# A change to a kernel

A Trainium2 kernel in Tile. Each change is traced through the code before it is run; then its result is given, and at the end why.

## The inputs

From the reference program:

~~~python
D_MODEL = 1024
BATCH = 1
SEQ = 256
DEPTH = 2
A_PAIRS = ((128, 1), (512, 4), (2048, 16))
A_GROUPS = len(A_PAIRS)
A_HEADS = 4
A_HEAD_DIM = 128
A_GROUP_WIDTH = A_HEADS * A_HEAD_DIM
A_QKV_WIDTH = A_GROUPS * A_GROUP_WIDTH
A_OUT = A_GROUP_WIDTH
A_BLOCK = 128
ROPE_THETA = 500000.0
ROT_DIM = A_HEAD_DIM // 4
B_HEAD_DIM = 128
B_HEADS = D_MODEL // B_HEAD_DIM
B_WIDTH = B_HEADS * B_HEAD_DIM
CONV_K = 4
CHUNK = 64
IN_WIDTHS = (A_QKV_WIDTH, A_QKV_WIDTH, A_QKV_WIDTH,
             3 * B_WIDTH,
             B_WIDTH,
             B_HEADS,
             B_HEADS,
             D_MODEL, D_MODEL)
N_IN = int(sum(IN_WIDTHS))
IN_SPLITS = [int(s) for s in np.cumsum(IN_WIDTHS)[:-1]]
D_FF = 2816
N_EXPERTS = 8
TOP_K = 2
D_EXPERT = 3584
N_DENSE = (DEPTH + 1) // 2
N_MOE = DEPTH // 2
DN_ALPHA = (2 * DEPTH) ** 0.25
DN_BETA = (8 * DEPTH) ** -0.25
LN_EPS = 1e-5
RMS_EPS = 1e-6
kernel_name = "hybrid_dilated_attn_gated_deltanet_moe_deepnorm"
~~~

The reference program's inputs, by name, type and shape:

~~~text
x: float32 [1, 256, 1024]
positions: int32 [1, 256]
w_in: float32 [2, 1024, 10768]
conv_w: float32 [2, 4, 3072]
a_log: float32 [2, 8]
dt_bias: float32 [2, 8]
dn_norm_w: float32 [2, 128]
w_branch_a: float32 [2, 512, 1024]
w_branch_b: float32 [2, 1024, 1024]
w_out: float32 [2, 1024, 1024]
ln1_g: float32 [2, 1024]
ln1_b: float32 [2, 1024]
ffn_w_gate: float32 [1, 1024, 2816]
ffn_w_up: float32 [1, 1024, 2816]
ffn_w_down: float32 [1, 2816, 1024]
router_w: float32 [1, 1024, 8]
moe_w_gate: float32 [1, 8, 1024, 3584]
moe_w_up: float32 [1, 8, 1024, 3584]
moe_w_down: float32 [1, 8, 3584, 1024]
ln2_g: float32 [2, 1024]
ln2_b: float32 [2, 1024]
~~~

## The kernel

This version passes the check below. Parts that the changes do not touch are left out, as marked.

~~~python
import math
from contextlib import ExitStack
import numpy as np
import concourse.bass as bass
import concourse.tile as tile
from concourse import mybir
F32 = mybir.dt.float32
F32R = mybir.dt.float32r
BF16 = mybir.dt.bfloat16
I32 = mybir.dt.int32
U32 = mybir.dt.uint32
AF = mybir.ActivationFunctionType
OP = mybir.AluOpType
AX = mybir.AxisListType
PSUM = bass.MemoryType.PSUM
P = 128
D = 1024
S = 256
DEPTH = 2
ALPHA = (2 * DEPTH) ** 0.25
LN_EPS = 1e-5
RMS_EPS = 1e-6
D_FF = 2816
NE = 8
D_EXP = 3584
NEG = -1.0e30
C_QB, C_Z, C_BA, C_GA, C_GB = 4608, 7680, 8704, 8720, 9744
INV_FREQ = (500000.0 ** (-np.arange(0, 32, 2, dtype=np.float64) / 32)).astype(np.float32)
def f32(ap):
    return ap.bitcast(F32)
def hlf(tiles):
    def f(k, t):
        x = tiles[k // 2][:, k % 2]
        return x[:, t * P:(t + 1) * P], x[:, S + t * P:S + (t + 1) * P]
    return f
class Stream:
    def __init__(self, k, raw, spl):
        self.k, self.raw_cap, self.spl_cap = k, raw, spl
        self.subs = []
        self.key = {}
        self.raw = {}
        self.split = {}
        self.n_dma = 0
        self.n_split = 0
        self.retired = 0
        self.done_subs = set()
    def caps(self, raw, spl):
        self.raw_cap, self.spl_cap = raw, spl
    def add(self, key, src, kb, n):
        first = len(self.subs)
        for h in range(0, kb, 2):
            self.subs.append((src[:, h:h + 2], n))
        self.key[key] = list(range(first, len(self.subs)))
    def dma_to(self, i):
        while self.n_dma <= min(i, len(self.subs) - 1):
            src, n = self.subs[self.n_dma]
            t = self.k.k4([P, 2, 512], name="raw")
            self.k.nc.sync.dma_start(t[:, :, :n], src)
            self.raw[self.n_dma] = t
            self.n_dma += 1
    def advance(self, need=0):
        nc = self.k.nc
        top = min(max(self.retired + self.spl_cap - 1, need), len(self.subs) - 1)
        while self.n_split <= top:
            i = self.n_split
            n = self.subs[i][1]
            self.dma_to(i)
            raw = self.raw.pop(i)
            hi = self.k.k4([P, 2, 512], F32R, name="whi")
            lo = self.k.k4([P, 2, 512], F32R, name="wlo")
            self.k.last_act = nc.scalar.copy(hi[:, :, :n], raw[:, :, :n])
            self.k.last_dve = nc.vector.tensor_tensor(lo[:, :, :n], raw[:, :, :n], f32(hi)[:, :, :n], op=OP.subtract)
            self.split[i] = (hi, lo, 2, n)
            self.n_split += 1
            self.dma_to(self.n_split + self.raw_cap - 1)
        self.dma_to(self.n_split + self.raw_cap - 1)
    def use(self, s):
        self.advance(s)
        return self.split[s]
    def retire(self, s):
        self.done_subs.add(s)
        del self.split[s]
        while self.retired in self.done_subs:
            self.done_subs.discard(self.retired)
            self.retired += 1
class Kern:
    def __init__(self, tc, A, out, dbg=None, stop=None):
        self.tc, self.nc, self.A, self.out = tc, tc.nc, A, out
        self.dbg = dbg or {}
        self.stop = stop
        self.chains = []
        self.fronts = []
        self.flags = set()
        self.unit = 0
    def add_chain(self, gen, name, gap=2, front=False):
        c = [gen, name, -100, gap]
        if front:
            self.fronts.append(c)
        else:
            self.chains.append(c)
    def step_chain(self, c):
        try:
            r = next(c[0])
        except StopIteration:
            (self.fronts if c in self.fronts else self.chains).remove(c)
            self.flags.add(c[1])
            return True
        if r is not None:
            return False
        c[2] = self.unit
        return True
# ... lines 112 to 124 left out
    def finish(self, names):
        guard = 0
        while not all(n in self.flags for n in names):
            self.unit += 1
            for c in list(self.fronts) + list(self.chains):
                self.step_chain(c)
            guard += 1
            assert guard < 10000, (names, [c[1] for c in self.chains])
    def run(self, gen, n=3):
        for _ in gen:
            self.tick(n)
    def k4(self, shape, dt=F32, name="k4"):
        return self.sp.tile(shape, dt, name=name, tag="k4", bufs=self.n4)
    def k2(self, shape, dt=F32, name="k2"):
        return self.sp.tile(shape, dt, name=name, tag="k2", bufs=self.n2)
    def xa(self, shape, name):
        return self.mp.tile(shape, F32, name=name, tag="xa", bufs=2)
    def acc(self, name="acc"):
        return self.pp.tile([P, 512], F32, name=name, tag="acc", bufs=4)
    def bg(self, name="bg"):
        return self.pp.tile([P, 512], F32, name=name, tag="bg", bufs=4)
    def small(self, shape, name, bufs=1, dt=F32):
        return self.mp.tile(shape, dt, name=name, tag=name, bufs=bufs)
    def dump(self, key, ap):
        if key in self.dbg:
            self.nc.gpsimd.dma_start(self.dbg[key], ap)
    def transpose_hl(self, src_blocks, dst, k0, t):
        nc = self.nc
        n = len(src_blocks)
        ps = self.bg("tp")
        for j, b in enumerate(src_blocks):
            nc.tensor.transpose(ps[:, j * P:(j + 1) * P], b, self.ident)
        for j in range(0, n, 2):
            v = ps[:, j * P:(j + 2) * P].rearrange("p (k c) -> p k c", c=P)
            d = dst[(k0 + j) // 2]
            hi = d[:, :, t * P:(t + 1) * P]
            self.last_act = nc.scalar.copy(hi, v)
            self.last_dve = nc.vector.tensor_tensor(d[:, :, S + t * P:S + (t + 1) * P], v, f32(hi), op=OP.subtract)
    def hl(self, kb, name):
        return [self.k4([P, 2, 512], F32R, name=name) for _ in range(kb // 2)]
    def constants(self):
        nc, A = self.nc, self.A
        cp = self.cp
        jp = cp.tile([P, S], I32, name="jp")
        nc.gpsimd.iota(jp, pattern=[[1, S]], base=0, channel_multiplier=-1)
        self.ident = cp.tile([P, P], F32, name="ident")
        nc.vector.tensor_scalar(self.ident, jp[:, :P], 0.0, None, op0=OP.is_equal)
        self.ones = cp.tile([P, P], F32, name="ones")
        nc.vector.memset(self.ones, 1.0)
        self.jp = jp
    def constants2(self):
        nc = self.nc
        cp = self.cp
        jp = self.jp
        self.triU = cp.tile([P, P], F32, name="triU")
        nc.vector.tensor_scalar(self.triU, jp[:, :P], 0.0, None, op0=OP.is_ge)
        self.triS = cp.tile([P, P], F32, name="triS")
        nc.vector.tensor_scalar(self.triS, jp[:, :P], 0.0, None, op0=OP.is_gt)
        self.mbD = cp.tile([P, P], F32, name="mbD")
        nc.vector.tensor_scalar(self.mbD, jp[:, :P], 0.0, NEG, op0=OP.is_lt, op1=OP.mult)
        self.mhalf = cp.tile([P, 16], F32, name="mhalf")
        nc.vector.memset(self.mhalf, -0.5)
    def masks(self):
        nc = self.nc
        cp = self.cp
        di = cp.tile([P, S], I32, name="di")
        nc.gpsimd.iota(di, pattern=[[-1, S]], base=P, channel_multiplier=1)
        self.amask = []
        ok = self.k2([P, 2, S], F32, name="mk_ok")
        mi = self.k2([P, S], I32, name="mk_i")
        for g, dil in enumerate((1, 4, 16)):
            m = cp.tile([P, S], BF16, name=f"am{g}")
            nc.vector.tensor_scalar(ok[:, 0], di, 0.0, None, op0=OP.is_lt)
            if dil == 1:
                nc.vector.tensor_scalar(ok[:, 1], di, 128.0, None, op0=OP.is_gt)
            else:
                nc.vector.tensor_scalar(mi, di, dil - 1, None, op0=OP.bitwise_and)
                nc.vector.tensor_scalar(ok[:, 1], mi, 0.0, None, op0=OP.is_gt)
            nc.vector.tensor_tensor(ok[:, 0], ok[:, 0], ok[:, 1], op=OP.add)
            nc.vector.tensor_scalar(m, ok[:, 0], 0.0, NEG, op0=OP.is_gt, op1=OP.mult)
            self.amask.append(m)
            yield
        pi = self.k2([P, 2, P], I32, name="mk_p")
        nc.gpsimd.iota(pi[:, 0], pattern=[[0, P]], base=0, channel_multiplier=1)
        nc.gpsimd.iota(pi[:, 1], pattern=[[1, P]], base=0, channel_multiplier=0)
        sh = self.k2([P, 2, P], I32, name="mk_s")
        od = self.k2([P, P], I32, name="mk_o")
        df = self.k2([P, 2, P], F32, name="mk_d")
        self.lmask = []
        for lv in range(7):
            if lv:
                nc.vector.tensor_scalar(sh, pi, lv, None, op0=OP.logical_shift_right)
            else:
                nc.vector.tensor_copy(sh, pi)
            a, b = (1, 0) if lv == 0 else (0, 1)
            nc.vector.tensor_scalar(od, sh[:, a], 1, None, op0=OP.bitwise_and)
            nc.vector.tensor_tensor(df[:, 0], sh[:, a], sh[:, b], op=OP.subtract)
            nc.vector.tensor_scalar(df[:, 0], df[:, 0], 1.0, -1.0 if lv == 0 else 1.0, op0=OP.is_equal, op1=OP.mult)
            nc.vector.tensor_copy(df[:, 1], od)
            m = cp.tile([P, P], BF16, name=f"lm{lv}")
            nc.vector.tensor_tensor(m, df[:, 0], df[:, 1], op=OP.mult)
            self.lmask.append(m)
            yield
    def rope_tables(self):
        nc, A = self.nc, self.A
        pos = self.pos
        posf = self.k2([P, 2], F32, name="posf")
        nc.vector.tensor_copy(posf, pos)
        ang = self.k2([P, 2, 2, 16], F32, name="ang")
        for i in range(16):
            nc.gpsimd.memset(ang[:, :, :, i], float(INV_FREQ[i]))
        nc.vector.tensor_tensor(ang, ang, posf[:, :, None, None].to_broadcast([P, 2, 2, 16]), op=OP.mult)
        kf = self.k2([P, 2, 2, 16], F32, name="kf")
        big = float(1.5 * 2 ** 23)
        nc.vector.tensor_scalar(kf[:, :, 0], ang[:, :, 0], float(1 / (2 * math.pi)), 0.25, op0=OP.mult, op1=OP.add)
        nc.vector.tensor_scalar(kf[:, :, 1], ang[:, :, 1], float(1 / (2 * math.pi)), None, op0=OP.mult)
        nc.vector.tensor_scalar(kf, kf, big, None, op0=OP.add)
        nc.vector.tensor_scalar(kf, kf, -big, None, op0=OP.add)
        c1 = 6.28125
        r1 = 2 * math.pi - c1
        c2 = float(np.float32(math.floor(r1 * 2 ** 21) / 2 ** 21))
        c3 = float(np.float32(r1 - c2))
        for c in (c1, c2, c3):
            nc.vector.scalar_tensor_tensor(ang, kf, -c, ang, op0=OP.mult, op1=OP.add)
        nc.vector.tensor_scalar(ang[:, :, 0], ang[:, :, 0], float(math.pi / 2), None, op0=OP.add)
        lim = float(np.nextafter(np.float32(math.pi), np.float32(0)))
        nc.vector.tensor_scalar(ang, ang, lim, -lim, op0=OP.min, op1=OP.max)
        cs = self.cp.tile([P, 2, 2, 16], F32, name="cossin")
        nc.scalar.activation(cs, ang, AF.Sin)
        self.cos2 = self.cp.tile([P, 2, 2, 16], F32, name="cos2")
        self.sin2 = self.cp.tile([P, 2, 2, 16], F32, name="sin2")
        for j in range(2):
            nc.vector.tensor_copy(self.cos2[:, :, j], cs[:, :, 0])
        nc.vector.tensor_scalar(self.sin2[:, :, 0], cs[:, :, 1], -1.0, None, op0=OP.mult)
        nc.vector.tensor_copy(self.sin2[:, :, 1], cs[:, :, 1])
    def start_up(self):
        with self.tc.issue_after(self.last_act.ins), self.tc.issue_after(self.last_dve.ins):
            self.prep_layer_small(self.L)
        yield
        with self.tc.issue_after(self.last_act.ins), self.tc.issue_after(self.last_dve.ins):
            self.rope_tables()
        for _ in self.masks():
            yield
    def w_in(self, l, c0, n, kg):
        return self.A["w_in"][l, kg * 512:(kg + 1) * 512, c0:c0 + n].rearrange("(k p) n -> p k n", p=P)
    def plan(self):
        W, A = self.W, self.A
        def sq(w, r0, kb, c0, n):
            return w[r0 * P:(r0 + kb) * P, c0:c0 + n].rearrange("(k p) n -> p k n", p=P)
        for l in range(DEPTH):
            wi = A["w_in"][l]
            for kg in range(2):
                W.add(("at", l, 0, 0, kg), sq(wi, 4 * kg, 4, 0, 512), 4, 512)
            for half in range(2):
                for part in range(3):
                    for kg in range(2):
                        W.add(("qb", l, half, part, kg), sq(wi, 4 * kg, 4, C_QB + part * 1024 + half * 512, 512), 4, 512)
            for g in range(3):
                for part in range(1 if g == 0 else 0, 3):
                    for kg in range(2):
                        W.add(("at", l, g, part, kg), sq(wi, 4 * kg, 4, part * 1536 + g * 512, 512), 4, 512)
                for nm, c0 in ((("z", C_Z),), (), (("ga", C_GA), ("gb", C_GB)))[g]:
                    for f in range(2):
                        for kg in range(2):
                            W.add((nm, l, f, kg), sq(wi, 4 * kg, 4, c0 + f * 512, 512), 4, 512)
            for f in range(2):
                W.add(("ba", l, f, 0), sq(A["w_branch_a"][l], 0, 4, f * 512, 512), 4, 512)
                for kg in range(2):
                    W.add(("bb", l, f, kg), sq(A["w_branch_b"][l], 4 * kg, 4, f * 512, 512), 4, 512)
            for kg in range(2):
                for f in range(2):
                    W.add(("wo", l, f, kg), sq(A["w_out"][l], 4 * kg, 4, f * 512, 512), 4, 512)
            if l % 2 == 0:
                for c in range(6):
                    n = min(512, D_FF - c * 512)
                    for nm, w in (("fg", A["ffn_w_gate"][0]), ("fu", A["ffn_w_up"][0])):
                        for kg in range(2):
                            W.add((nm, c, kg), sq(w, 4 * kg, 4, c * 512, n), 4, n)
                for kg in range(6):
                    kb = min(4, 22 - kg * 4)
                    for f in range(2):
                        W.add(("fd", kg, f), sq(A["ffn_w_down"][0], 4 * kg, kb, f * 512, 512), kb, 512)
            else:
                prev = None
                for e in range(NE):
                    for c in range(7):
                        for nm, w in (("mg", A["moe_w_gate"][0, e]), ("mu", A["moe_w_up"][0, e])):
                            for kg in range(2):
                                W.add((nm, e, c, kg), sq(w, 4 * kg, 4, c * 512, 512), 4, 512)
                        if prev:
                            for f in range(2):
                                W.add(("md",) + prev + (f,), sq(A["moe_w_down"][0, prev[0]], 4 * prev[1], 4, f * 512, 512), 4, 512)
                        prev = (e, c)
                for f in range(2):
                    W.add(("md",) + prev + (f,), sq(A["moe_w_down"][0, prev[0]], 4 * prev[1], 4, f * 512, 512), 4, 512)
    def gemm(self, keys, accs, x, first=True, last=True, tiles=(0, 1)):
        nc, W = self.nc, self.W
        subs = [(s, k0) for key, k0 in keys for k0, s in zip(range(k0, 99, 2), W.key[key])]
        for i, (s, k0) in enumerate(subs):
            hi, lo, kb, n = W.use(s)
            for kk in range(kb):
                st = first and i == 0 and kk == 0
                en = last and i == len(subs) - 1 and kk == kb - 1
                for t in tiles:
                    xh, xl = x(k0 + kk, t)
                    o = accs[t][:, :n]
                    nc.tensor.matmul(o, lhsT=xh, rhs=hi[:, kk, :n], start=st, stop=False)
                    nc.tensor.matmul(o, lhsT=xh, rhs=lo[:, kk, :n], start=False, stop=False)
                    nc.tensor.matmul(o, lhsT=xl, rhs=hi[:, kk, :n], start=False, stop=en)
                if kk == kb - 1:
                    W.retire(s)
                yield
    def gemm_hold(self, groups, accs, x, first=True):
        nc, W = self.nc, self.W
        subs = [[(s, k) for key, k0 in g for k, s in zip(range(k0, 99, 2), W.key[key])] for g in groups]
        order = sorted((s, j, k) for j, g in enumerate(subs) for s, k in g)
        for t in range(2):
            for s, j, k0 in order:
                hi, lo, kb, n = W.use(s)
                for kk in range(kb):
                    st = first and (s, k0) == subs[j][0] and kk == 0
                    en = (s, k0) == subs[j][-1] and kk == kb - 1
                    xh, xl = x(k0 + kk, t)
                    o = accs[t][j][:, :n]
                    nc.tensor.matmul(o, lhsT=xh, rhs=hi[:, kk, :n], start=st, stop=False)
                    nc.tensor.matmul(o, lhsT=xh, rhs=lo[:, kk, :n], start=False, stop=False)
                    nc.tensor.matmul(o, lhsT=xl, rhs=hi[:, kk, :n], start=False, stop=en)
                if t == 1:
                    W.retire(s)
                yield
            yield t
    def hold(self, groups, accs, x, done, first=True):
        for r in self.gemm_hold(groups, accs, x, first):
            if r is None:
                self.tick()
            else:
                done(r)
    def load_layer_small(self, l, q):
        nc, A = self.nc, self.A
        L = {}
        w16 = self.small([P, 8, 16], "w16", 1)
        q.dma_start(w16, A["w_in"][l, :, C_BA:C_BA + 16].rearrange("(k p) n -> p k n", p=P))
        wh = self.small([P, 8, 16], "w16h", 1, F32R)
        wl = self.small([P, 8, 16], "w16l", 1, F32R)
        cw = self.k2([96, P], F32, name="cwraw")
        q.dma_start(cw, A["conv_w"][l].rearrange("j (b p) -> (j b) p", p=P))
        al = self.small([P, 2, 8], "alog", 1)
        def bc(v, n):
            return bass.AP(tensor=v.tensor, offset=v.offset, ap=[[0, P], [1, n]])
        q.dma_start(al[:, 0], bc(A["a_log"][l], 8))
        q.dma_start(al[:, 1], bc(A["dt_bias"][l], 8))
        nw = self.small([P, P], "nw", 1)
        q.dma_start(nw, bc(A["dn_norm_w"][l], P))
        L.update(w16=w16, wh=wh, wl=wl, cw=cw, al=al, nw=nw)
        return L
    def prep_layer_small(self, L):
        nc = self.nc
        nc.scalar.copy(L["wh"], L["w16"])
        nc.vector.tensor_tensor(L["wl"], L["w16"], f32(L["wh"]), op=OP.subtract)
        ps = self.bg("cwT")
        nc.tensor.transpose(ps[:, :96], L["cw"], self.ident[:96, :96])
        L["cwT"] = self.small([P, 96], "cwT", 1)
        nc.scalar.copy(L["cwT"], ps[:, :96])
        nc.scalar.activation(L["al"][:, 0], L["al"][:, 0], AF.Exp)
    def narrow(self, wh, wl, n, name):
        nc = self.nc
        ps = self.bg(name)
        for k in range(8):
            xk = self.xhl[k // 2][:, k % 2]
            nc.tensor.matmul(ps[:n, :S], lhsT=wh[:, k], rhs=xk[:, :S], start=(k == 0), stop=False)
            nc.tensor.matmul(ps[:n, :S], lhsT=wh[:, k], rhs=xk[:, S:], start=False, stop=False)
            nc.tensor.matmul(ps[:n, :S], lhsT=wl[:, k], rhs=xk[:, :S], start=False, stop=(k == 7))
        r = self.k2([n, S], name=name + "r")
        nc.vector.tensor_copy(r, ps[:n, :S])
        ps = self.bg(name)
        for t in range(2):
            nc.tensor.transpose(ps[:, t * n:(t + 1) * n], r[:, t * P:(t + 1) * P], self.ident[:n, :n])
        o = self.small([P, 2, n], name, 1)
        nc.vector.tensor_copy(o, ps[:, :2 * n].rearrange("p (t c) -> p t c", t=2))
        return o
    def beta_decay(self, L):
        nc = self.nc
        yield from self.wait(("start",))
        ba = self.narrow(L["wh"], L["wl"], 16, "ba")
        yield
        beta = self.small([P, 2, 8], "beta", 1)
        nc.scalar.activation(beta, ba[:, :, :8], AF.Tanh, scale=0.5)
        nc.vector.tensor_scalar(beta, beta, 0.5, 0.5, op0=OP.mult, op1=OP.add)
        x = self.small([P, 2, 8], "sp_x", 1)
# ... lines 414 to 437 left out
        G = self.small([P, 2, 8], "G", 1)
# ... lines 439 to 447 left out
    def qb_gemm(self, l, half, part, L):
# ... lines 449 to 451 left out
        for s, k0 in subs:
            hi, lo, kb, n = W.use(s)
            for kk in range(2):
                k = k0 + kk
                for b in range(4):
                    o = a[b // 2][:, (b % 2) * S:(b % 2 + 1) * S]
                    w = slice(b * P, (b + 1) * P)
                    nc.tensor.matmul(o, lhsT=hi[:, kk, w], rhs=self.xhl[k // 2][:, k % 2, :S],
                                     start=(k == 0 and b % 2 == 0), stop=False,
                                     skip_group_check=True)
                    nc.tensor.matmul(o, lhsT=hi[:, kk, w], rhs=self.xhl[k // 2][:, k % 2, S:], start=False, stop=False,
                                     skip_group_check=True)
                    nc.tensor.matmul(o, lhsT=lo[:, kk, w], rhs=self.xhl[k // 2][:, k % 2, :S], start=False, stop=(k == 7),
                                     skip_group_check=True)
                if kk == 1:
                    W.retire(s)
                yield
# ... lines 469 to 472 left out
        for b in range(4):
            cv = cvs[:, b, 1:]
            self.add_chain(self.conv(L, half, part, b, cv), ("conv", l, half, part, b), 1, front=True)
        yield
    def conv(self, L, half, part, b, cv):
# ... lines 478 to 480 left out
        y = self.mp.tile([P, S], F32, name="cy", tag="cy", bufs=3)
        th = self.mp.tile([P, S], F32, name="cth", tag="cth", bufs=3)
# ... lines 483 to 487 left out
        if part == 2:
            dst = L["vT", half][:, b]
            nc.vector.scalar_tensor_tensor(dst, th, 1.0, y, op0=OP.add, op1=OP.mult)
        else:
            for c in range(2):
                nc.vector.scalar_tensor_tensor(L["kq", half, c][:, b, 1 - part], th[:, c * P:(c + 1) * P], 1.0,
                                               y[:, c * P:(c + 1) * P], op0=OP.add, op1=OP.mult)
    def wait(self, *names):
        while not all(n in self.flags for n in names):
            yield "wait"
    def stats(self, l, L, half):
        nc = self.nc
        yield from self.wait(*[("conv", l, half, p, b) for p in range(2) for b in range(4)], ("bd", l))
        H = [P, 4, P]
# ... lines 502 to 531 left out
    def delta(self, l, L, half, c):
# ... lines 533 to 538 left out
        H = [P, 4, P]
# ... lines 540 to 566 left out
        LT = self.k2(H, name="LT")
        AT = self.k2(H, name="AT")
# ... lines 569 to 581 left out
        E = self.k2(H, name="E")
# ... lines 583 to 609 left out
        if c == 0:
            kt = L["kt", half]
            nc.vector.tensor_tensor(kt, kt, bcs(sc[:, 3, 0]), op=OP.mult)
            yield
        else:
            yield from self.wait(("S", l, half))
            Sst = L["S", half]
# ... lines 617 to 640 left out
        for h in range(4):
            o = ps[:, h * P:(h + 1) * P]
            nc.tensor.matmul(o, lhsT=AT[:, h], rhs=vw[:, h], start=True, stop=(c == 0))
            if c == 1:
                nc.tensor.matmul(o, lhsT=qE[:, h], rhs=Sst[:, h], start=False, stop=True)
        ot = self.k2(H, name="ot")
        nc.scalar.copy(ot, v4(ps))
# ... lines 648 to 663 left out
        yield
        if c == 0 or ("bT", l, half) not in L:
            if ("bT", l, half) not in L:
                L["bT", l, half] = True
                self.bT[half] = self.hl(4, "bT")
        self.transpose_hl([zw[:, (half * 4 + h) * P:(half * 4 + h + 1) * P] for h in range(4)], self.bT[half], 0, c)
    def at_gemm(self, l, g, part, L):
        nc = self.nc
        a = [self.acc("at0"), self.acc("at1")]
        x = self.k4([P, 2, 512], name="qkv"[part] + "n")
        keys = [(("at", l, g, part, kg), 4 * kg) for kg in range(2)]
        if (g, part) == (0, 0):
            for r in self.gemm_hold([keys], {t: [a[t]] for t in range(2)}, hlf(self.xhl)):
                if r is not None:
                    nc.scalar.copy(x[:, r], a[r])
                yield
        else:
            yield from self.gemm(keys, a, hlf(self.xhl))
            for t in range(2):
                nc.scalar.copy(x[:, t], a[t])
        L["at", g, part] = x
        if part < 2:
            self.add_chain(self.rope(x, L, l, g, part), ("rope", l, g, part), 2)
        else:
            self.flags.add(("v", l, g))
        if part == 0:
            self.add_chain(self.attention(l, L, g), ("attn", l, g), 2)
        yield
    def rope(self, x, L, l, g, part):
# ... lines 693 to 695 left out
        for t in range(2):
            xr = x[:, t].rearrange("p (h d) -> p h d", h=4)[:, :, :32].rearrange("p h (j i) -> p h j i", j=2)
            a = self.mp.tile(A4, F32, name="ra", tag="ra", bufs=2)
            b = self.mp.tile(A4, F32, name="rb", tag="rb", bufs=2)
# ... lines 700 to 714 left out
    def attention(self, l, L, g):
# ... lines 716 to 721 left out
        O = self.k4([P, 2, 512], name="O")
        nm = self.small([P, 4], "nm", 3)
        pr = []
        for t in range(2):
            K = P * (t + 1)
            s = self.k4([P, 4, K], name="sc") if t else self.k2([P, 4, K], name="sc")
            mask = self.amask[g][:, S - K:]
            per = 512 // K
# ... lines 730 to 767 left out
    def combine(self, l, L):
        nc = self.nc
        M = self.small([P, 2, 4], "cM", 1)
# ... lines 771 to 785 left out
        H = [P, 4, P]
# ... lines 787 to 799 left out
    def nat(self, keys, x):
        a = [self.acc("n0"), self.acc("n1")]
        yield from self.gemm(keys, a, x)
        return a
    def z_gemm(self, l, f, L):
        nc = self.nc
        a = yield from self.nat([(("z", l, f, kg), 4 * kg) for kg in range(2)], hlf(self.xhl))
        for t in range(2):
            if f == 0:
# ... lines 809 to 817 left out
    def gate_gemm(self, l, nm, f, L):
        nc = self.nc
        a = yield from self.nat([((nm, l, f, kg), 4 * kg) for kg in range(2)], hlf(self.xhl))
        for t in range(2):
            if f == 0:
                L[nm, t] = self.k4([P, D], name=nm)
            nc.scalar.activation(L[nm, t][:, f * 512:(f + 1) * 512], a[t], AF.Tanh, scale=0.5)
        yield
    def branch(self, l, f, L):
        nc = self.nc
        fs = slice(f * 512, (f + 1) * 512)
        aa = yield from self.nat([(("ba", l, f, 0), 0)], hlf(self.aT))
        for t in range(2):
            ga = L["ga", t][:, fs]
            nc.vector.scalar_tensor_tensor(ga, ga, 1.0, aa[t], op0=OP.add, op1=OP.mult)
        yield
        ab = [self.acc("b0"), self.acc("b1")]
        keys = [(("bb", l, f, kg), 4 * kg) for kg in range(2)]
        yield from self.gemm(keys, ab, hlf(self.bT[0] + self.bT[1]))
        for t in range(2):
            ga, gb = L["ga", t][:, fs], L["gb", t][:, fs]
            nc.vector.scalar_tensor_tensor(gb, gb, 1.0, ab[t], op0=OP.add, op1=OP.mult)
            nc.vector.tensor_tensor(ga, ga, gb, op=OP.add)
            self.add_chain(self.merge_t(L, f, t), ("mrg", l, f, t), 1, front=True)
        yield
    def merge_t(self, L, f, t):
        yield "later"
        if t == 0:
            self.mT += self.hl(4, "mT")
        self.transpose_hl([L["ga", t][:, (f * 4 + k) * P:(f * 4 + k + 1) * P] for k in range(4)], self.mT, f * 4, t)
    def layer_norm(self, t, eps, g, b, dst, halves=2):
        nc = self.nc
        x = self.x[t]
        st = self.small([P, 2, 6], "bnst", 2)
        for h in range(2):
            nc.vector.bn_stats(st[:, h], x[:, h * 512:(h + 1) * 512])
        mv = self.small([P, 4], "bnmv", 2)
        nc.vector.bn_aggr(mv[:, 0:2], st)
        nc.vector.tensor_scalar(mv[:, 2:3], mv[:, 1:2], eps, None, op0=OP.add)
        nc.gpsimd.tensor_tensor(mv[:, 3:4], mv[:, 2:3], self.mhalf[:, 0:1], op=OP.pow)
        for h in range(2):
            s = slice(h * 512, (h + 1) * 512)
            nc.vector.scalar_tensor_tensor(x[:, s], x[:, s], mv[:, 0:1], g[:, s], op0=OP.subtract, op1=OP.mult)
            nc.vector.scalar_tensor_tensor(x[:, s], x[:, s], mv[:, 3:4], b[:, s], op0=OP.mult, op1=OP.add)
            if dst is not None:
                self.transpose_hl([x[:, (h * 4 + k) * P:(h * 4 + k + 1) * P] for k in range(4)], dst, h * 4, t)
    def ln_params(self, which, l):
        nc = self.nc
        out = []
        for s in "gb":
            t = self.k4([P, D], name="ln" + s)
            v = self.A[f"ln{which}_{s}"][l]
            nc.gpsimd.dma_start(t, bass.AP(tensor=v.tensor, offset=v.offset, ap=[[0, P], [1, D]]))
            out.append(t)
        return out
    def layer(self, l):
        nc = self.nc
        L = self.L
        if l:
            self.prep_layer_small(L)
        for half in range(2):
            for c in range(2):
                L["kq", half, c] = self.k4([P, 4, 2, P], name="kq")
        self.run(self.at_gemm(l, 0, 0, L))
        if l == 0:
            self.add_chain(self.start_up(), ("start",), 2)
        self.W.caps(*self.CAP_MID)
        self.add_chain(self.beta_decay(L), ("bd", l), 2)
        for half in range(2):
            L["vT", half] = self.k4([P, 4, S], name="vT")
            for part in range(3):
                self.run(self.qb_gemm(l, half, part, L))
            self.add_chain(self.stats(l, L, half), ("stats", l, half), 2)
            for c in range(2):
                self.add_chain(self.delta(l, L, half, c), ("delta", l, half, c), 2)
        for g in range(3):
            for part in range(1 if g == 0 else 0, 3):
                self.run(self.at_gemm(l, g, part, L))
            if g == 0:
                for f in range(2):
                    self.run(self.z_gemm(l, f, L))
        for nm in ("ga", "gb"):
            for f in range(2):
                self.run(self.gate_gemm(l, nm, f, L))
        self.finish([("attn", l, 2)])
        self.finish([("delta", l, h, c) for h in range(2) for c in range(2)])
        for t in range(2):
            self.dump(f"yb{l}_{t}", L["zw", t])
            self.dump(f"ya{l}_{t}", L["O", 0][:, t])
        self.mT = []
        for f in range(2):
            self.run(self.branch(l, f, L))
        g1, b1 = self.ln_params(1, l)
        self.x = self.load_x(l)
        self.W.caps(*self.CAP_WO)
        wa = {t: [self.acc("wo"), self.acc("wo")] for t in range(2)}
        self.finish([("mrg", l, f, t) for f in range(2) for t in range(2)])
        def done(t):
            for f in range(2):
                xs = self.x[t][:, f * 512:(f + 1) * 512]
                nc.vector.scalar_tensor_tensor(xs, xs, 2.0 * ALPHA, wa[t][f], op0=OP.mult, op1=OP.add)
            self.layer_norm(t, 4 * LN_EPS, g1, b1, self.xhl)
            self.dump(f"x1_{l}_{t}", self.x[t])
        self.hold([[(("wo", l, f, kg), 4 * kg) for kg in range(2)] for f in range(2)], wa, hlf(self.mT), done)
    def ffn(self):
        nc = self.nc
        if True:
            self.L = self.load_layer_small(1, nc.gpsimd)
        hT = []
        xk = hlf(self.xhl)
        for c in range(6):
            n = min(512, D_FF - 512 * c)
            kb = n // P
            ht = self.hl(kb, "hT")
            hT += ht
            kg_ = [[((nm, c, kg), 4 * kg) for kg in range(2)] for nm in ("fg", "fu")]
            gs = [self.k2([P, 512], name="fgs") for _ in range(2)]
            def up(t, au):
                nc.vector.tensor_tensor(gs[t][:, :n], gs[t][:, :n], au[:, :n], op=OP.mult)
                self.add_chain(self.ffn_t(gs[t], ht, t), ("ffn", c, t), 1, front=True)
            if c == 0:
                a = {t: [self.acc("fg"), self.acc("fu")] for t in range(2)}
                def done(t):
                    nc.scalar.activation(gs[t][:, :n], a[t][0][:, :n], AF.Silu)
                    up(t, a[t][1])
                self.hold(kg_, a, xk, done)
                self.W.caps(*self.CAP_FFN)
            else:
                ag = [self.acc("fg0"), self.acc("fg1")]
                self.run(self.gemm(kg_[0], ag, xk))
# ... lines 948 to 956 left out
        for kg in range(4):
            self.finish([("ffn", kg, t) for t in range(2)])
            for f in range(2):
                self.run(self.gemm([(("fd", kg, f), 4 * kg)], {t: acc[t][f] for t in range(2)}, hk, first=(kg == 0),
                                   last=False))
        self.finish([("ffn", kg, t) for kg in (4, 5) for t in range(2)])
        self.W.caps(*self.CAP_FD)
        def done(t):
            for f in range(2):
                xs = self.x[t][:, f * 512:(f + 1) * 512]
                nc.vector.scalar_tensor_tensor(xs, xs, ALPHA, acc[t][f], op0=OP.mult, op1=OP.add)
            self.layer_norm(t, LN_EPS, g2, b2, self.xhl)
            nc.gpsimd.dma_start(self.xd[t * P:(t + 1) * P, :], self.x[t])
            self.dump(f"x2_0_{t}", self.x[t])
        self.hold([[(("fd", kg, f), 4 * kg) for kg in (4, 5)] for f in range(2)], acc, hk, done, first=False)
    def ffn_t(self, g, ht, t):
        nc = self.nc
        yield "later"
        n = 2 * len(ht)
        ps = self.bg("tp")
        for j in range(n):
            nc.tensor.transpose(ps[:, j * P:(j + 1) * P], g[:, j * P:(j + 1) * P], self.ident)
        for j in range(len(ht)):
            v = ps[:, j * S:(j + 1) * S].rearrange("p (k c) -> p k c", c=P)
            hi = ht[j][:, :, t * P:(t + 1) * P]
            nc.scalar.copy(hi, v)
            nc.vector.tensor_tensor(ht[j][:, :, S + t * P:S + (t + 1) * P], v, f32(hi), op=OP.subtract)
    def router(self):
        nc = self.nc
        rw = self.small([P, 8, 8], "w16", 1)
        nc.gpsimd.dma_start(rw, self.A["router_w"][0].rearrange("(k p) n -> p k n", p=P))
        rh = self.small([P, 8, 8], "w16h", 1, F32R)
        rl = self.small([P, 8, 8], "w16l", 1, F32R)
        nc.scalar.copy(rh, rw)
        nc.vector.tensor_tensor(rl, rw, f32(rh), op=OP.subtract)
        return self.narrow(rh, rl, 8, "lg")
    def route(self, lg):
# ... lines 994 to 997 left out
        self.ioP = cp.tile([P, P], F32, name="ioP")
# ... lines 999 to 1022 left out
        nc.tensor.matmul(ps[:, 0:8], lhsT=self.triS, rhs=sel[:, 0], start=True, stop=True)
        nc.tensor.matmul(ps[:, 8:16], lhsT=self.ones, rhs=sel[:, 0], start=True, stop=False)
        nc.tensor.matmul(ps[:, 8:16], lhsT=self.triS, rhs=sel[:, 1], start=False, stop=True)
        nc.tensor.matmul(ps[:, 16:24], lhsT=self.ones, rhs=sel[:, 0], start=True, stop=False)
        nc.tensor.matmul(ps[:, 16:24], lhsT=self.ones, rhs=sel[:, 1], start=False, stop=True)
        rk = self.small([P, 2, 8], "rk")
        nc.vector.scalar_tensor_tensor(rk, ps[:, :16].rearrange("p (t e) -> p t e", t=2), 1.0, sel, op0=OP.add, op1=OP.mult)
# ... lines 1030 to 1051 left out
    def slots(self, e):
# ... lines 1053 to 1058 left out
        PT = self.mp.tile([P, S], F32R, name="PT", tag="PT", bufs=2)
# ... lines 1060 to 1064 left out
    def hidden_t(self, h, key):
        nc = self.nc
        yield "later"
        ps = self.bg("ht")
        for j in range(4):
            nc.tensor.transpose(ps[:, j * P:(j + 1) * P], h[:, j * P:(j + 1) * P], self.ident)
        ht = self.k4([P, 4, S], F32R, name="hte")
        v = ps.rearrange("p (k c) -> p k c", c=P)
        nc.scalar.copy(ht[:, :, :P], v)
        nc.vector.tensor_tensor(ht[:, :, P:], v, f32(ht)[:, :, :P], op=OP.subtract)
        self.ht[key] = ht
    def scatter(self, e, oe):
# ... lines 1077 to 1079 left out
        for f in range(2):
            hi = self.k2([P, 512], F32R, name="oh")
            lo = self.k2([P, 512], F32R, name="ol")
            nc.scalar.activation(hi, oe[f], AF.Copy, scale=gs)
            nc.vector.scalar_tensor_tensor(lo, oe[f], gs, f32(hi), op0=OP.mult, op1=OP.subtract)
            hl.append((hi, lo))
        yield
        for f in range(2):
            for t in range(2):
                ps = self.bg("sc")
                nc.tensor.matmul(ps, lhsT=PT[:, t * P:(t + 1) * P], rhs=hl[f][0], start=True, stop=False)
                nc.tensor.matmul(ps, lhsT=PT[:, t * P:(t + 1) * P], rhs=hl[f][1], start=False, stop=True)
                ys = self.x[t][:, f * 512:(f + 1) * 512]
                nc.vector.tensor_tensor(ys, ys, ps, op=OP.add)
                yield
    def down(self, e, c):
        if c == 0:
            self.oe = [self.bg("oe"), self.bg("oe")]
        self.finish([("ht", e, c)])
        ht = self.ht.pop((e, c))
        def xf(k, t):
            return ht[:, k - 4 * c, :P], ht[:, k - 4 * c, P:]
        for f in range(2):
            yield from self.gemm([(("md", e, c, f), 4 * c)], {0: self.oe[f]}, xf, first=(c == 0), last=(c == 6), tiles=(0,))
        if c == 6:
            self.add_chain(self.scatter(e, self.oe), ("scat", e), 2)
    def expert(self, e, c, nm):
        a = self.acc(nm)
        xf = hlf(self.xe[e // 2])
        yield from self.gemm([((nm, e, c, kg), 4 * kg) for kg in range(2)], {e % 2: a}, xf, tiles=(e % 2,))
        return a
    def moe(self, lg):
        tc, nc, A = self.tc, self.nc, self.A
        if True:
            self.route(lg)
            self.xn = [[], []]
            for t in range(2):
                hi = self.k4([P, D], F32R, name="xnh")
                lo = self.k4([P, D], F32R, name="xnl")
                nc.scalar.copy(hi, self.x[t])
                nc.vector.tensor_tensor(lo, self.x[t], f32(hi), op=OP.subtract)
                self.xn[0].append(hi)
                self.xn[1].append(lo)
            self.Pt = [self.k4([P, NE, P], F32R, name="Pt") for _ in range(2)]
# ... lines 1124 to 1132 left out
            for e in range(NE):
                self.add_chain(self.slots(e), ("slots", e), 1)
                for c in range(7):
                    if e % 2 == 1 and c == 4 and e < NE - 1:
                        self.add_chain(self.gather(e // 2 + 1), ("gather", e // 2 + 1), 1)
                    if c == 0 and e % 2 == 0 and e:
                        self.finish([("gather", e // 2)])
                    res = {}
                    def go(nm):
                        res[nm] = yield from self.expert(e, c, nm)
# ... lines 1143 to 1146 left out
                    nc.vector.tensor_tensor(g, g, res["mu"], op=OP.mult)
                    self.add_chain(self.hidden_t(g, (e, c)), ("ht", e, c), 1, front=True)
                    if prev:
                        self.run(self.down(*prev))
# ... lines 1151 to 1158 left out
    def overflow(self):
# ... lines 1160 to 1165 left out
        nc.vector.tensor_copy(gt, self.gt)
        with tc.If(n > P):
            with tc.For_i(0, NE, 1) as e:
                def w(nm, r0, c0):
                    return A[nm][0, bass.ds(e, 1), r0:r0 + 256, c0:c0 + 512].rearrange("o (k p) n -> p (o k) n", p=P)
                def load(nm, r0, c0):
                    ts = [self.k4([P, 2, 512], name="raw") for _ in range(2)]
                    for j, t in enumerate(ts):
                        nc.sync.dma_start(t, w(nm, r0 + 256 * j, c0))
                    return ts
# ... lines 1176 to 1194 left out
                for c in range(7):
                    a = {}
                    for nm in ("moe_w_gate", "moe_w_up"):
                        a[nm] = self.acc(nm)
                        for kg in range(2):
                            wt = load(nm, kg * 512, c * 512)
                            for kk in range(4):
                                k = 4 * kg + kk
                                nc.tensor.matmul(a[nm], lhsT=xe[:, k], rhs=wt[kk // 2][:, kk % 2], start=(k == 0), stop=(k == 7))
                    g = self.k2([P, 512], name="mgs")
                    nc.scalar.activation(g, a["moe_w_gate"], AF.Silu)
                    nc.vector.tensor_tensor(g, g, a["moe_w_up"], op=OP.mult)
                    ps = self.bg("ht")
                    for j in range(4):
                        nc.tensor.transpose(ps[:, j * P:(j + 1) * P], g[:, j * P:(j + 1) * P], self.ident)
                    ht = self.k2([P, 4, P], name="ht2")
                    nc.scalar.copy(ht, ps.rearrange("p (k c) -> p k c", c=P))
                    for f in range(2):
                        wt = load("moe_w_down", c * 512, f * 512)
                        for kk in range(4):
                            nc.tensor.matmul(oe[f], lhsT=ht[:, kk], rhs=wt[kk // 2][:, kk % 2], start=(c == 0 and kk == 0),
                                             stop=(c == 6 and kk == 3))
                for f in range(2):
                    o = self.k2([P, 512], name="o2")
                    nc.vector.tensor_scalar(o, oe[f], pt[:, S:S + 1], None, op0=OP.mult)
                    for t in range(2):
                        ps = self.bg("sc")
                        nc.tensor.matmul(ps, lhsT=pt[:, t * P:(t + 1) * P], rhs=o, start=True, stop=True)
                        ys = self.x[t][:, f * 512:(f + 1) * 512]
                        nc.vector.tensor_tensor(ys, ys, ps, op=OP.add)
                for j, v in enumerate((rk, gt)):
                    nc.vector.tensor_copy(tm[:, j], v)
                    nc.vector.tensor_copy(v[:, :, 0:7], tm[:, j, :, 1:8])
    def load_x(self, l):
        x = [self.xa([P, D], f"x{t}") for t in range(2)]
        for t in range(2):
            src = self.A["x"][0] if l == 0 else self.xd
            self.nc.gpsimd.dma_start(x[t], src[t * P:(t + 1) * P, :])
        return x
    def build(self):
        tc, nc, A = self.tc, self.nc, self.A
        self.n4, self.n2 = 36, 15
        self.CAP_MID = (6, 4)
        self.CAP_WO = (6, 9)
        self.CAP_FFN = (8, 5)
        self.CAP_FD = (6, 7)
        self.CAP_MOE = (10, 5)
        with ExitStack() as es:
            self.cp = es.enter_context(tc.tile_pool(name="consts", bufs=1))
            self.mp = es.enter_context(tc.tile_pool(name="misc", bufs=1))
            self.pp = es.enter_context(tc.tile_pool(name="psum", bufs=1, space=PSUM))
            xd = es.enter_context(tc.tile_pool(name="xd", bufs=1, space=bass.MemoryType.DRAM))
            self.xd = xd.tile([S, D], F32, name="xd")
            self.sp = es.enter_context(tc.tile_pool(name="slots", bufs=1))
            self.W = Stream(self, 6, 6)
            self.plan()
            self.x = [self.xa([P, D], f"x{t}") for t in range(2)]
            for h in range(2):
                nc.sync.dma_start(self.x[0][:, h * 512:(h + 1) * 512], A["x"][0, :P, h * 512:(h + 1) * 512])
            self.W.dma_to(1)
            nc.sync.dma_start(self.x[1], A["x"][0, P:, :])
            self.W.dma_to(3)
            self.L = self.load_layer_small(0, nc.sync)
            self.pos = self.small([P, 2], "pos", 1, I32)
            with nc.allow_non_contiguous_dma(reason="positions"):
                nc.sync.dma_start(self.pos, A["positions"][0].rearrange("(t p) -> p t", p=P))
            self.xhl = self.hl(8, "xhl")
            self.bT = [None, None]
            self.constants()
            for t in range(2):
                for h in range(2):
                    self.transpose_hl([self.x[t][:, (h * 4 + k) * P:(h * 4 + k + 1) * P] for k in range(4)],
                                      self.xhl, h * 4, t)
            self.constants2()
            self.W.advance()
            self.layer(0)
            if self.stop == "l0":
                return self.end()
            self.ffn()
            if self.stop == "f0":
                return self.end()
            self.layer(1)
            if self.stop == "l1":
                return self.end()
            self.W.caps(*self.CAP_MOE)
            self.moe(self.router())
    def end(self):
        for t in range(2):
            self.nc.gpsimd.dma_start(self.out[0, t * P:(t + 1) * P, :], self.x[t])
_INS = ["x", "positions", "w_in", "conv_w", "a_log", "dt_bias", "dn_norm_w", "w_branch_a", "w_branch_b", "w_out",
        "ln1_g", "ln1_b", "ffn_w_gate", "ffn_w_up", "ffn_w_down", "router_w", "moe_w_gate", "moe_w_up",
        "moe_w_down", "ln2_g", "ln2_b"]
def kernel(**inputs):
    import concourse.bacc as bacc
    from concourse.bass_utils import run_bass_kernel_spmd
    nc = bacc.Bacc("TRN2", target_bir_lowering=False, num_devices=1)
    arrays, aps = {}, {}
    for name in _INS:
        a = np.ascontiguousarray(inputs[name])
        arrays["in_" + name] = a
        aps[name] = nc.dram_tensor("in_" + name, a.shape, mybir.dt.from_np(a.dtype), kind="ExternalInput").ap()
    out = nc.dram_tensor("out_x", (1, S, D), F32, kind="ExternalOutput").ap()
    with tile.TileContext(nc) as tc:
        Kern(tc, aps, out).build()
    r = run_bass_kernel_spmd(nc, [arrays], core_ids=[0])
    return r.results[0]["out_x"]
~~~

## The check

Each version is built for the chip and then run in the instruction-level simulator with its race detector on. The run must end, and the outputs must be finite and agree with the reference within bounds. A version can fail by a data race, a semaphore race, a deadlock, NaN or inf, wrong values, a read of memory that it has not written, or a refusal by the build. The simulator fills memory that was never written with NaN and refuses most reads of bytes that still belong to an earlier tile. Tile gives a tile its slot at its first write; tiles of one tag take their slots in the order in which the code first writes them, while other ready work may be reordered; a deadlock over slots is found when the kernel is built.

## Change 1, to the kernel above

~~~diff
--- before.py
+++ after.py
@@ -257,11 +257,25 @@
             nc.vector.tensor_copy(self.cos2[:, :, j], cs[:, :, 0])
         nc.vector.tensor_scalar(self.sin2[:, :, 0], cs[:, :, 1], -1.0, None, op0=OP.mult)
         nc.vector.tensor_copy(self.sin2[:, :, 1], cs[:, :, 1])
+    def behind(self, *ins):
+        es = ExitStack()
+        for i in ins:
+            es.enter_context(self.tc.issue_after(i.ins))
+        return es
+    def x_parts(self, t):
+        for h in range(2):
+            with self.behind(*([self.last_act, self.last_dve] if h or t else [])):
+                self.transpose_hl([self.x[t][:, (h * 4 + k) * P:(h * 4 + k + 1) * P] for k in range(4)], self.xhl, h * 4, t)
+    def x_late(self):
+        for _ in range(2):
+            yield
+        with self.behind(self.last_pe):
+            self.x_parts(1)
     def start_up(self):
-        with self.tc.issue_after(self.last_act.ins), self.tc.issue_after(self.last_dve.ins):
+        with self.behind(self.last_act, self.last_dve):
             self.prep_layer_small(self.L)
         yield
-        with self.tc.issue_after(self.last_act.ins), self.tc.issue_after(self.last_dve.ins):
+        with self.behind(self.last_act, self.last_dve):
             self.rope_tables()
         for _ in self.masks():
             yield
@@ -348,7 +362,7 @@
                     o = accs[t][j][:, :n]
                     nc.tensor.matmul(o, lhsT=xh, rhs=hi[:, kk, :n], start=st, stop=False)
                     nc.tensor.matmul(o, lhsT=xh, rhs=lo[:, kk, :n], start=False, stop=False)
-                    nc.tensor.matmul(o, lhsT=xl, rhs=hi[:, kk, :n], start=False, stop=en)
+                    self.last_pe = nc.tensor.matmul(o, lhsT=xl, rhs=hi[:, kk, :n], start=False, stop=en)
                 if t == 1:
                     W.retire(s)
                 yield
@@ -878,6 +892,8 @@
         for half in range(2):
             for c in range(2):
                 L["kq", half, c] = self.k4([P, 4, 2, P], name="kq")
+        if l == 0:
+            self.add_chain(self.x_late(), ("x",), 1)
         self.run(self.at_gemm(l, 0, 0, L))
         if l == 0:
             self.add_chain(self.start_up(), ("start",), 2)
@@ -1261,10 +1277,7 @@
             self.xhl = self.hl(8, "xhl")
             self.bT = [None, None]
             self.constants()
-            for t in range(2):
-                for h in range(2):
-                    self.transpose_hl([self.x[t][:, (h * 4 + k) * P:(h * 4 + k + 1) * P] for k in range(4)],
-                                      self.xhl, h * 4, t)
+            self.x_parts(0)
             self.constants2()
             self.W.advance()
             self.layer(0)
~~~

### Trace

1. The diff, hunk by hunk.
 - `behind(*ins)`: a helper that enters one `issue_after` per instruction in an `ExitStack`.
 - `x_parts(t)`: the transposes of one token tile, two calls of `transpose_hl`. They touch `self.x[t]`, two "bg" banks and the `xhl` columns of tile t.
 - `x_late()`: a generator with two yields, then `x_parts(1)` behind `self.last_pe`.
 - `start_up`: the same two edges, now through `behind`.
 - `gemm_hold`: stores the third matmul of each group as `self.last_pe`.
 - `layer`: for l == 0, adds chain `("x",)` with gap 1 before `at_gemm(0, 0, 0)`.
 - `build`: only `x_parts(0)` now runs before `constants2` and `W.advance()`.

2. Is `behind` a sound context manager? `es.enter_context(...)` runs when the helper is called, and `with es` then enters a stack that returns itself and pops all contexts on exit. With no arguments it is an empty stack. In `x_parts(0)` with h = 0, `[...] if h or t else []` takes the empty list, so `self.last_act` is not evaluated before it exists. With h = 1 both names have just been set inside `transpose_hl`: `self.last_act = nc.scalar.copy(hi, v)` and `self.last_dve = nc.vector.tensor_tensor(...)`. No context stays open across a yield, because `x_late` yields before its `with` and `start_up` yields between its blocks.

3. Who writes `self.last_pe` before it is read? `x_late` reads it on its third step. Its steps happen here only in a tick, and `run` ticks after a yield of `at_gemm`. The first such yield follows the three matmuls for t = 0, s = 0, kk = 0, so the name is already set. The use is `i.ins`, the field the earlier code took from scalar and vector results. The printed lines do not show what a matmul call returns; an instruction handle like those of the other engines is the ordinary reading.

4. Is the second half of `xhl` written in program order before it is read? `gemm_hold` walks t = 0 completely first. `keys` has kg = 0 and 1 with `kb` = 4, and `Stream.add` splits each into two subs, so there are 4 subs of 2 blocks: 8 yields for t = 0, then `yield t`. `at_gemm` passes on every one, making 9 ticks before the first matmul with t = 1.
 The body of `tick` is left out. The chain starts with `c[2] = -100` and gap 1, and `step_chain` sets `c[2] = self.unit` after each bare yield. It needs three steps. One step per tick puts `x_parts(1)` after the third yield; even a step every second tick puts it after the fifth. No other chain is present at l == 0 then: `start_up` is added after the run, and `beta_decay` later still. Thus on either reading 9 ticks exceed what is needed. Nothing waits on the `("x",)` flag, so this count is the only guard in trace order.

5. First trips: t = 0 reads `x[:, 0:128]` and `x[:, 256:384]` of each `xhl` block. `x_parts(0)` wrote exactly those: `t * P:(t + 1) * P` and `S + t * P:S + (t + 1) * P` for h = 0 (tiles 0 and 1) and h = 1 (tiles 2 and 3). All 8 blocks are covered.
 Last trips: t = 1 reads `128:256` and `384:512`, written by `x_parts(1)` at the same formulas with t = 1. Tile sees the write before the read in the trace and adds the semaphore from ACT and DVE to PE. If it treats the write as overlapping the first three t = 0 groups' reads, the write merely waits for earlier matmuls.

6. Do other readers see the second half? `qb_gemm` reads `:S` and `S:`, and `narrow` all 512 columns. Both are traced after `run(self.at_gemm(l, 0, 0, L))` ends, and by step 4 `x_parts(1)` precedes the t = 1 matmuls inside that run. `beta_decay` also starts with `self.wait(("start",))`.

7. Slots of "k4". Could a changed first-write order break allocation? Before: raw 0 to 3, the four `xhl` tiles, then the splits. Each `xhl` tile was first written at t = 0, and `x_parts(0)` still writes all four before `W.advance()`. The order is unchanged and no tile is added.

8. Does `x[1]` still hold its data at the later read? Tag "xa" has bufs=2, holding x0 and x1. The next tiles of the tag come from `qb_gemm`, after this run, and their first writes wait for release of the old ones, which depends on every accessor, the late transposes included.

9. PSUM banks. "acc" has 4 and "bg" has 4, 8 banks in all. `at_gemm` holds `at0` in "acc" while the two `tp` tiles of `x_parts(1)` take "bg" slots 2 and 3. The next "bg" tile, `cwT`, waits for the first to be released. Transposes inside an open accumulation group could clear written-bits, and the Trainium skill says in its PSUM page that such a clear covers only the bank of the output; these are other banks, so at0's sum is untouched.

10. Can the ordering edges close a cycle? In `x_parts(1)` the PE transposes follow `last_pe`, the third t = 0 group's matmul. That matmul needs sub 1 split and the `x_parts(0)` columns.
 The ACT and DVE parts follow `last_act` and `last_dve`. With `spl_cap` 6 and `retired` 0, `W.advance()` splits subs 0 to 5 in `build`. No retire happens while t = 0, so these names are sub 5's split. That split waits on a raw DMA and a free slot, neither depending on `x[1]`'s transposes. For h = 1 they point at h = 0's own copies. All edges lead to instructions traced earlier, and no slot needed by those is held until a later one.

11. Engine neighbours. PE: transposes sit between matmul groups 3 and 4, with `x[1]` and `ident` in SBUF. ACT and DVE read the PSUM tile one after the other; `f32(hi)` makes DVE depend on the ACT copy, and same-bank accesses are serialised by Tile. `constants2` moves ahead of `x_parts(1)`, and reads only `jp`. Operand shapes and dtypes are those of the former loop.

12. `start_up` uses `last_act` and `last_dve` after the run, so its edges point at the latest split or the x copies, all earlier. Same edges as before.

13. Weighing: no fault was found on the printed lines. The riskiest new access is the t = 1 read of `xhl`, guarded only by chain pacing. It is closed by `gemm_hold` finishing t = 0 with 8 block yields and `yield t` against the three steps of `x_late`. What remains is the unseen `tick` and the matmul return value. The forecast is that the version passes.

Verdict before the run: it passes the check (chance of passing: 88 in 100).

### Result

The version passed the check.

## Why change 1 passed

A near version read memory that it had not written, or went out of bounds:

~~~text
RuntimeError: Attempt to read data for sbuf tensor xhl_96 (id: 19) accessed memory that's uninitialized
~~~

From that version to this one:

~~~diff
--- before.py
+++ after.py
@@ -268,5 +268,5 @@
                 self.transpose_hl([self.x[t][:, (h * 4 + k) * P:(h * 4 + k + 1) * P] for k in range(4)], self.xhl, h * 4, t)
     def x_late(self):
-        for _ in range(6):
+        for _ in range(2):
             yield
         with self.behind(self.last_pe):
~~~

The likeliest place to break is the t = 1 pass of `gemm_hold`, which reads the `xhl` columns that only `x_parts(1)` writes before it. Nothing in the printed code waits on the flag `("x",)`, so the writes must simply be traced before the reads. `at_gemm` yields 5 times before the first t = 1 matmul: once for each of 4 subs, since the `yield` in `gemm_hold` stands outside the `kk` loop, then `yield t`. `run` ticks after each.

`for _ in range(2):` lets the third step of `x_late` write the columns. At one step every tick that is tick 3; at one step every second tick it is tick 5, the last in time. `range(6)` needs a seventh step. Stepping every tick, it would come at tick 7; every second tick, at tick 13; both are too late. The near version's read of uninitialized `xhl_96` is what either pace predicts, though the message names neither instruction nor columns; `tick` is left out, so the pace stays unknown.

The deciding rule comes from the code and the stated behaviour of Tile: dependencies follow trace order, so a read traced before its write gets no wait for it. The message supports this.

On a chip. No chip run of this version is shown, and a pass in the simulator leaves that open.

The trace in hindsight. Step 4 made the deciding comparison, ticks against three steps, with this count "the only guard in trace order", but it miscounted the ticks. The `yield` in `gemm_hold` comes once per sub, not once per block, so t = 0 gives 4 yields and, with `yield t`, 5 ticks, not 8 and 9. Its paces for the new version are right, but at one step every second tick no tick is to spare. Step 13 repeats the false count in "8 block yields". Step 3 is false where the first yield follows the three matmuls of kk = 0: it follows the six of both blocks. The near version fails at either pace, so it does not tell them apart; the pass settles the doubt left by the unseen `tick`.

Step 11 is false where it says "transposes sit between matmul groups 3 and 4". Each sub's yield follows two groups, so the third step is traced after group 6 at one step per tick, or after group 8, the last of t = 0, at one step every second tick. Steps 5 ("the first three t = 0 groups' reads") and 10 ("the third t = 0 group's matmul", which "needs sub 1 split") carry the same count; the sub is 2 or 3, which `W.advance()` has also split. No conclusion changes.

Step 3 guessed that a matmul call returns a handle with `.ins`; the build settles that.

To carry over. When a prologue write is moved into a paced background chain without a flag wait, count the ticks before the first reader against the steps the chain needs, at the slowest pace `tick` can give it.
